# A change to a kernel

A Trainium2 kernel in raw Bass. Each change is traced through the code before it is run; then its result is given, and at the end why.

## The inputs

From the reference program:

~~~python
D_MODEL = 1024
BATCH = 1
SEQ = 1024
DEPTH = 1
DEC_BATCH = 8
DEC_SEQ = 4
PAST_LEN = 2048
PAGE_SIZE = 128
N_HEADS = 8
N_KV_HEADS = 2
HEAD_DIM = 64
Q_GROUP = N_HEADS // N_KV_HEADS
WINDOW = 128
ATTN_WIDTH = N_HEADS * HEAD_DIM
KV_WIDTH = N_KV_HEADS * HEAD_DIM
SGU_GROUPS = 4
SGU_WIDTH = D_MODEL // 2
SGU_GROUP_DIM = SGU_WIDTH // SGU_GROUPS
CHUNK = 128
N_GROUPS = 4
EXPERTS_PER_GROUP = 4
N_EXPERTS = N_GROUPS * EXPERTS_PER_GROUP
TOP_K = 2
D_EXPERT = 256
D_IN = ATTN_WIDTH + 2 * KV_WIDTH + 2 * SGU_WIDTH + 2 * D_MODEL
EPS = 1e-6
NEG_INF = -1e30
kernel_name = "hybrid_swa_sink_sgu_hmoe_step"
_drawn_inputs = setup_inputs
def setup_inputs(seed: int = 0) -> dict:
    key = jax.random.key(seed)
    ks = jax.random.split(key, 26)
    def nrm(k, shape, scale):
        return jax.random.normal(k, shape, jnp.float32) * scale
    cache_shape = (DEPTH, DEC_BATCH, WINDOW, N_KV_HEADS, HEAD_DIM)
    return {
        "x_prompt": nrm(ks[0], (BATCH, SEQ, D_MODEL), 1.0),
        "x_sample": nrm(ks[1], (DEC_BATCH, DEC_SEQ, D_MODEL), 1.0),
        "cache_k_win": nrm(ks[2], cache_shape, 1.0),
        "cache_v_win": nrm(ks[3], cache_shape, 1.0),
        "norm1_g": 1.0 + nrm(ks[4], (DEPTH, D_MODEL), 0.02),
        "w_in": nrm(ks[5], (DEPTH, D_MODEL, D_IN), D_MODEL ** -0.5),
        "q_norm_g": 1.0 + nrm(ks[6], (DEPTH, HEAD_DIM), 0.02),
        "k_norm_g": 1.0 + nrm(ks[7], (DEPTH, HEAD_DIM), 0.02),
        "attn_sinks": nrm(ks[8], (DEPTH, N_HEADS), 0.5),
        "ln_v_g": 1.0 + nrm(ks[9], (DEPTH, SGU_WIDTH), 0.02),
        "ln_v_b": nrm(ks[10], (DEPTH, SGU_WIDTH), 0.02),
        "w_spatial": nrm(ks[11], (DEPTH, SGU_GROUPS, CHUNK, CHUNK), 0.5 * CHUNK ** -0.5),
        "b_spatial": 1.0 + nrm(ks[12], (DEPTH, SGU_GROUPS, CHUNK), 0.1),
        "w_branch_a": nrm(ks[13], (DEPTH, ATTN_WIDTH, D_MODEL), ATTN_WIDTH ** -0.5),
        "w_branch_b": nrm(ks[14], (DEPTH, SGU_WIDTH, D_MODEL), SGU_WIDTH ** -0.5),
        "w_out": nrm(ks[15], (DEPTH, D_MODEL, D_MODEL), D_MODEL ** -0.5),
        "norm2_g": 1.0 + nrm(ks[16], (DEPTH, D_MODEL), 0.02),
        "w_router_group": nrm(ks[17], (DEPTH, D_MODEL, N_GROUPS), D_MODEL ** -0.5),
        "b_router_group": nrm(ks[18], (DEPTH, N_GROUPS), 0.01),
        "w_router_expert": nrm(ks[19], (DEPTH, D_MODEL, N_EXPERTS), D_MODEL ** -0.5),
        "b_router_expert": nrm(ks[20], (DEPTH, N_EXPERTS), 0.01),
        "w_exp_gate": nrm(ks[21], (DEPTH, N_EXPERTS, D_MODEL, D_EXPERT), D_MODEL ** -0.5),
        "w_exp_up": nrm(ks[22], (DEPTH, N_EXPERTS, D_MODEL, D_EXPERT), D_MODEL ** -0.5),
        "w_exp_down": nrm(ks[23], (DEPTH, N_EXPERTS, D_EXPERT, D_MODEL), D_EXPERT ** -0.5),
    }
def setup_inputs(seed=0):
    import zlib
    import numpy as np
    out = dict(_drawn_inputs(seed))
    spreads = {}
    factors = {'q_norm_g': 7.52,
     'k_norm_g': 2.701,
     'attn_sinks': 64.0,
     'ln_v_g': 24.016,
     'ln_v_b': 22.647,
     'b_router_group': 3.91,
     'b_router_expert': 12.592,
     'norm2_g': 3.42}
    for name, (base, spread) in spreads.items():
        noise = np.random.default_rng([zlib.crc32(name.encode()), seed]).standard_normal(out[name].shape)
        drawn = base * np.exp(spread * noise) if base else spread * noise
        out[name] = __import__('jax').numpy.asarray(drawn.astype(out[name].dtype))
    for name, factor in factors.items():
        out[name] = (out[name] * factor).astype(out[name].dtype)
    return out
~~~

## The kernel

This version passes the check below. Parts that the changes do not touch are left out, as marked.

~~~python
import math
from contextlib import ExitStack
import concourse.bass as bass
from concourse import mybir
F32 = mybir.dt.float32
F32R = mybir.dt.float32r
I32 = mybir.dt.int32
ALU = mybir.AluOpType
ACT = mybir.ActivationFunctionType
AX_X = mybir.AxisListType.X
P = 128
D = 1024
KD = D // P
SEQ = 1024
DEC_B, DEC_T = 8, 4
NS = DEC_B * DEC_T
NTOK = SEQ + NS
PT = SEQ // P
NT = PT + 1
# ... lines 20 to 23 left out
WIN = 128
NP = QKV // P
SG = 4
# ... lines 27 to 31 left out
OFF_GB = OFF_GA + D
TC = NTOK // 3
NG, EPG = 4, 4
NE = NG * EPG
NR = NG + NE
DE = 256
EPS = 1e-6
NEG = -1e30
SLOT = 128
# ... lines 41 to 46 stand in the diff
    return P if t < PT else NS
def toks(t):
    return slice(t * P, t * P + rows(t))
def product(eng, out, lhs, rhs, nk, first=True, last=True):
    for k in range(nk):
        lh, ll = lhs(k)
        rh, rl = rhs(k)
        eng.matmul(out, lh, rh, start=first and k == 0, stop=False)
        eng.matmul(out, lh, rl, start=False, stop=False)
        mm = eng.matmul(out, ll, rh, start=False, stop=last and k == nk - 1)
# ... lines 57 to 59 left out
def bank(psum, n):
    return psum[:, n, :]
class Step:
    def __init__(self, eng, sem):
        self.eng, self.sem, self.n = eng, sem, 0
    def did(self, ins):
        self.n += 1
        ins.then_inc(self.sem, 1)
        self.eng.wait_ge(self.sem, self.n)
class Flow:
    def __init__(self, sem, start=2):
        self.sem, self.start = sem, start
# ... lines 72 to 75 left out
    def wait(self, eng, n):
        eng.wait_ge(self.sem, self.after(n))
# ... lines 78 to 80 left out
def attention_phase(nc, io, keep, psum):
    ident, hT, oaT = keep["ident"], (keep["hT_hi"], keep["hT_lo"]), (keep["oaT_hi"], keep["oaT_lo"])
    SK = WIN + NS
    with ExitStack() as ctx:
        def sb(name, shape, dt=F32):
            return ctx.enter_context(nc.sbuf_tensor(name, shape, dt))
# ... lines 87 to 89 left out
        def sem(name):
            keep["used"].append(keep["early_semaphores"].enter_context(nc.semaphore("a_" + name)))
            return keep["used"][-1]
# ... lines 93 to 96 left out
        keep["mixT"] = mixT = keep["mixing"].enter_context(nc.sbuf_tensor("mixT", [P, SG, NTOK], F32))
# ... lines 98 to 203 left out
        def _(sp):
            def load_x(t):
                if t >= 2:
                    sp.wait_ge(x_normed, t - 1)
                sp.dma_start(x_in[0:rows(t), t % 2, :], io["x"][toks(t), :]).then_inc(x_came[t % 2], DMA)
# ... lines 209 to 269 left out
            sp.dma_start(io["new_vs"].rearrange("a b t g c -> (a b t) (g c)"), vs[0:NS, PT % 2, :]).then_inc(vs_stored, DMA)
            sp.wait_ge(vs_stored, DMA)
        @block.gpsimd
        def _(pool):
            step = Step(pool, pool_step)
            step.did(pool.memset(ident[:, :], 0.0))
            pool.affine_select(out=ident[:, :], in_=ident[:, :], compare_op=ALU.not_equal, fill=1.0, base=0,
                               pattern=[[-1, P]], channel_multiplier=1).then_inc(ident_made, 1)
# ... lines 278 to 281 left out
            pool.affine_select(out=mask[:, :], in_=mask[:, :], compare_op=ALU.is_ge, fill=NEG, base=WIN,
                               pattern=[[-1, 2 * WIN]], channel_multiplier=1).then_inc(masks_made, 1)
# ... lines 284 to 287 left out
            def h_low(t):
                for half in range(2):
                    pool.wait_ge(h_hi_made, 2 * t + half + 1)
                    ks = slice(4 * half, 4 * half + 4)
                    pool.tensor_tensor(hT[1][:, ks, toks(t)], h_raw[:, half, :, 0:rows(t)],
                                       hT[0][:, ks, toks(t)].bitcast(F32), ALU.subtract).then_inc(h_lo_made, 1)
# ... lines 294 to 302 left out
            def sample_mask(g):
# ... lines 304 to 310 left out
                pool.affine_select(out=new, in_=new, compare_op=ALU.is_ge, fill=NEG, base=0,
                                   pattern=[[-DEC_T, DEC_B], [-1, DEC_T]], channel_multiplier=1).then_inc(masks_made, 1)
# ... lines 313 to 333 left out
            pool.affine_select(out=w_mixT[:, :, :], in_=w_mixT[:, :, :], compare_op=ALU.is_ge, fill=0.0, base=0,
                               pattern=[[0, SG], [1, P]], channel_multiplier=-1).then_inc(mix_ready, 1)
            pool.wait_ge(mix_ready, 1)
            for t in range(NT):
# ... lines 338 to 342 left out
                if t == PT - 1:
# ... lines 344 to 346 left out
                    pool.affine_select(out=w_mixT_s[:, :, :], in_=w_mixT_s[:, :, :], compare_op=ALU.is_ge, fill=0.0, base=0,
                                       pattern=[[0, SG], [1, NS]], channel_multiplier=-1).then_inc(mix_ready, 1)
# ... lines 349 to 503 left out
        def _(pe):
# ... lines 505 to 578 left out
            def values(t, gp):
# ... lines 580 to 584 left out
                first = block_keys(t) // WIN
# ... lines 586 to 716 left out
        def _(dve):
# ... lines 718 to 723 left out
            def h_scale(t):
# ... lines 725 to 728 left out
                for half in range(2):
                    ks = slice(4 * half, 4 * half + 4)
                    dve.tensor_tensor(h_raw[:, half, :, 0:n],
                                      bank(psum, 6 + half).rearrange("p (k c) -> p k c", k=4)[:, :, 0:n],
                                      g1[:, ks].unsqueeze(2).broadcast_to([P, 4, n]), ALU.mult).then_inc(h_scaled, 1)
# ... lines 734 to 743 left out
            def k_scale(t):
# ... lines 745 to 748 left out
                dve.tensor_tensor(k_norm[0:n, :, :], z[0:n, AW:].rearrange("p (k d) -> p k d", d=HD),
                                  qkr[0:n, HEADS:].unsqueeze(2).broadcast_to([n, KV, HD]), ALU.mult).then_inc(k_normed, 1)
                if t == PT:
                    dve.wait_ge(k_out_stored, DMA)
                if t >= PT - 1:
                    dve.wait_ge(k_normed, t + 1)
                    dve.tensor_tensor(k_out[0:n, :, :], k_norm[0:n, :, :],
                                      k_gain[0:n, :].unsqueeze(1).broadcast_to([n, KV, HD]), ALU.mult).then_inc(k_out_made, 1)
# ... lines 757 to 782 left out
            def copy_pT(t, gp):
# ... lines 784 to 787 left out
                first = block_keys(t) // WIN
                dve.tensor_copy(pT[:, first:, :, :].rearrange("p a g c -> p (a g c)"),
                                psum[:, 6 + first:8, :].rearrange("p a c -> p (a c)")).then_inc(pT_copied, 1)
            def invert_dens(t):
# ... lines 792 to 796 left out
                dve.reciprocal(o_sb[:, :, :, :].rearrange("p g k d -> p (g k) d"),
                               rden[:, :, :].rearrange("p a n -> p (a n)").unsqueeze(2).broadcast_to([P, HEADS, HD])).then_inc(rd_made, 1)
# ... lines 799 to 802 left out
            def oa_low(t):
                dve.wait_ge(oa_hi_made, t + 1)
                src = o_n if t < PT else bank(psum, 4)
                dve.tensor_tensor(oaT[1][:, :, toks(t)],
                                  src.rearrange("p (k c) -> p k c", k=KE)[:, :, 0:rows(t)],
                                  oaT[0][:, :, toks(t)].bitcast(F32), ALU.subtract).then_inc(oa_lo_made, 1)
# ... lines 809 to 878 left out
            def add_bias(t):
                n = rows(t)
                dve.wait_ge(mixed, t + 1)
                out, sums = mixT[:, :, toks(t)], bank(psum, 6 + t % 2).rearrange("p (h i) -> p h i", h=SG)[:, :, 0:n]
                add = b_mix[:, :, :]
                if t == PT:
                    out, sums = (a.rearrange("p h (b t) -> p h b t", b=DEC_B) for a in (out, sums))
                    add = b_mix_s[:, :, :].unsqueeze(2).broadcast_to([P, SG, DEC_B, DEC_T])
                dve.tensor_tensor(out, sums, add, ALU.add).then_inc(mix_added, 1)
# ... lines 888 to 907 left out
            dve.tensor_scalar(ntop[:, :, 0:1], top[:, 0:KV].unsqueeze(2), -1.0, None, ALU.mult).then_inc(ss_ready, 1)
# ... lines 909 to 941 left out
        def sb(name, shape, dt=F32):
            return ctx.enter_context(nc.sbuf_tensor(name, shape, dt))
        def sem(name):
            return keep["semaphores"].enter_context(nc.semaphore("u_" + name))
# ... lines 946 to 1049 left out
def gates_phase(nc, io, keep, psum):
# ... lines 1051 to 1053 left out
    with ExitStack() as ctx:
        def sb(name, shape, dt=F32):
            return ctx.enter_context(nc.sbuf_tensor(name, shape, dt))
        def sem(name):
            return keep["semaphores"].enter_context(nc.semaphore("g_" + name))
# ... lines 1059 to 1139 left out
        def _(dve):
# ... lines 1141 to 1152 left out
            def step(q, d, ab):
# ... lines 1154 to 1157 left out
                for c in range(3):
# ... lines 1159 to 1163 left out
                    dve.tensor_tensor(out, bank(psum, pair(ab, c) + 1)[:, 0:TC].unsqueeze(1), gate[:, (ab + c) % 2, :].unsqueeze(1),
# ... lines 1165 to 1170 left out
def wait(eng, sem, n):
    if n > 0:
        eng.wait_ge(sem, n)
def routing_constants(nc, stack):
# ... lines 1175 to 1181 stand in the diff
def merge_moe_phase(nc, io, keep, psum):
    hT, ident, y, lg = (keep["hT_hi"], keep["hT_lo"]), keep["ident"], keep["y"], keep["lg"]
    h2 = keep["h2"]
    gu_flat, dn_raw = keep["gu_raw"], keep["dn_raw"]
    bias, consts, slot_wr = keep["bias"], keep["consts"], keep["slot_wr"]
    gather_at, scatter_at, step_plan = keep["gather_at"], keep["scatter_at"], keep["step_plan"]
# ... lines 1188 to 1190 left out
    HD2 = D // 2
    RING = 4
    with ExitStack() as ctx:
        def sb(name, shape, dt=F32):
            return ctx.enter_context(nc.sbuf_tensor(name, shape, dt))
        def sem(name):
            return keep["semaphores"].enter_context(nc.semaphore("x_" + name))
        g2, w_r = sb("g2_t", [P, KD]), sb("w_router", [P, KD, NR])
        square_sums = keep["square_sums"]
        merging = ExitStack()
# ... lines 1201 to 1205 left out
        g2_rows, squares = brief_sb("g2_rows", [P, D]), brief_sb("squares", [P, NT, P])
        yT = brief_sb("yT", [P, 2, NTOK])
        merging.close()
        dn_hi, dn_lo = sb("x_dn_hi", [P, 2, KF * D], F32R), sb("x_dn_lo", [P, 2, KF * D], F32R)
        sb("behind_dn", [P, 3 * 2 * KD * P + 2 * NTOK - 4 * KF * D])
        xT_lo = sb("x_xT_lo", [P, 2, KD, P], F32R)
        sb("behind_rows", [P, NT * P + D - 2 * KD * P])
# ... lines 1213 to 1217 left out
        token_room = yT[:, :, :].rearrange("p b n -> p (b n)")
# ... lines 1219 to 1228 left out
        yss, r2, g_top, pr_top, ratio, g_sum = (brief([NT]) for _ in range(6))
        logits = brief([NT, NR])
        g_exp, g_pick = brief([NT, NG]), brief([NT, NG])
        eq, e_sel = brief([NT, EPG]), brief([NT, EPG])
        sel4 = brief([NT, NG, EPG])
        e_top, wts = brief([2, NT]), brief([2, NT])
        e_pick = brief([2, NT, EPG])
        chosen = brief([2, NT, NG, EPG])
        before = brief([NE, NT + 1])
        over, place = brief([NE, NT]), brief([NE, NT])
        steps_of, step_end = brief([NE]), brief([NE])
        picked = brief([2, NT, NE])
        slot, slot_hi, slot_lo = brief([2, NT]), brief([2, NT]), brief([2, NT])
        slot_i, slot_hi_i, slot_lo_i = brief([2, NT], I32), brief([2, NT], I32), brief([2, NT], I32)
# ... lines 1243 to 1253 stand in the diff
        silu, hid = y[:, RING + 3, 0:DE], y[:, RING + 3, DE:2 * DE]
        const_in = sem("const_in")
        w_in, x_in = [sem("w_in_even"), sem("w_in_odd")], [sem("x_in_even"), sem("x_in_odd")]
        h2_hi, h2_lo, w_r_made, zeroed = sem("h2_hi"), sem("h2_lo"), sem("w_r_made"), sem("zeroed")
# ... lines 1258 to 1263 stand in the diff
        stored, hn_stored, gu_in, dn_in = keep["stored"], keep["hn_stored"], keep["gu_in"], keep["dn_in"]
# ... lines 1265 to 1271 stand in the diff
        passed = sem("passed")
        gu_hi_made, gu_lo_made = Flow(sem("gu_hi_made"), 4), Flow(sem("gu_lo_made"), 4)
# ... lines 1274 to 1282 left out
        def chunk(d):
            return slice(d * P, (d + 1) * P)
        def split(d):
            return keep["first_o"] if d == 0 else (w_hi[:, d % 2], w_lo[:, d % 2])
        def over_steps(eng, step, last):
            used = eng.value_load(step_plan[0:1, 0, PLANNED:PLANNED + 1], min_val=NE, max_val=MOST_STEPS)
            for s in range(RING):
                step(s, s)
            with eng.Fori(1, MOST_STEPS // RING) as i:
                with eng.If(i * RING + 1 <= used):
                    step(i * RING, 0)
                    for r in range(1, RING):
                        with eng.If(i * RING + (r + 1) <= used):
                            step(i * RING + r, r)
            last(used)
        def splits_of(eng, s):
            return eng.value_load(step_plan[0:1, 0, bass.ds(s, 1)], min_val=0, max_val=4 * NE - 1)
        def experts_of(eng, s):
            return eng.value_load(step_plan[0:1, 1, bass.ds(s, 1)], min_val=0, max_val=NE * NE - 1)
        def first(s):
            return isinstance(s, int) and s == 0
        def times(s, r):
            return (s - r) * (DMA // RING) + DMA
        @block.sync
        def _(sp):
# ... lines 1308 to 1313 left out
            def store(d):
                sp.wait_ge(y_copied, d + 1)
                sp.wait_ge(y_rest, d + 1)
                sp.dma_start(io["y"][0:SEQ, chunk(d)].rearrange("(t p) c -> p t c", p=P),
                             y[:, 0:PT, chunk(d)]).then_inc(keep["stored"], DMA)
# ... lines 1319 to 1321 left out
                sp.dma_start(io["hn"][SEQ:NTOK, chunk(d)], squares[0:NS, PT, :]).then_inc(keep["hn_stored"], DMA)
# ... lines 1323 to 1326 left out
            sp.dma_start(w_r[:, :, :], io["w_router"]).then_inc(const_in, DMA)
# ... lines 1328 to 1331 left out
            sp.dma_start(io["y"][NTOK:NTOK + SLOT, :].rearrange("n (k c) -> n k c", c=P),
                         consts["zeros"][:, :].unsqueeze(1).broadcast_to([P, KD, P])).then_inc(keep["stored"], DMA)
# ... lines 1334 to 1339 left out
            def load_up(i):
                gu_hi_made.wait(sp, 2 * i - 3)
                gu_lo_made.wait(sp, 2 * i - 3)
                sp.dma_start(gu_flat[:, i % 2], io["w_gu"][i], max_dma_last_dim=4 * D).then_inc(gu_in[i % 2], DMA)
            def load_down(i):
                dn_hi_made.wait(sp, i - 2)
                dn_lo_made.wait(sp, i - 2)
                sp.dma_start(dn_raw[:, i % 2], io["w_dn"][i], max_dma_last_dim=4 * D).then_inc(dn_in[i % 2], DMA)
            for d in range(KD):
# ... lines 1349 to 1358 left out
                if d in (1, 2):
                    sp.wait_ge(h2_lo, KD)
                    sp.dma_start(gu_flat[:, d - 1], io["w_gu"][d - 1], max_dma_last_dim=4 * D).then_inc(keep["gu_in"][d - 1], DMA)
                if d in (3, 4):
                    sp.dma_start(dn_raw[:, d - 3], io["w_dn"][d - 3], max_dma_last_dim=4 * D).then_inc(keep["dn_in"][d - 3], DMA)
            store(KD - 1)
            sp.dma_start(io["y"][SEQ:NTOK, :], y[0:NS, PT, :]).then_inc(keep["stored"], DMA)
# ... lines 1366 to 1372 left out
            for i in range(3, NE):
                landed(i)
                if i + 1 < NE:
                    load_up(i + 1)
                down_landed(i)
                if i + 1 < NE:
                    load_down(i + 1)
        @block.gpsimd
        def _(pool):
            step = Step(pool, pool_step)
            did = step.did
            c = consts
            kw = dict(allow_small_or_imprecise_dtypes=True)
# ... lines 1386 to 1389 left out
            did(pool.affine_select(out=c["lower"][:, :], in_=c["lower"][:, :], compare_op=ALU.is_ge, fill=0.0, base=-1,
                                   pattern=[[1, P]], channel_multiplier=-1))
            did(pool.iota(c["prio"][:, :], [[-1, EPG]], base=EPG, channel_multiplier=0, **kw))
# ... lines 1393 to 1399 stand in the diff
            did(pool.memset(c["away"][:, :], 0.0))
            for q in range(NS, P, 32):
                did(pool.memset(c["number"][q:q + 32, PT:NT], 0.0))
# ... lines 1403 to 1409 left out
            pool.sem_inc(at_made.sem, RING)
            pool.wait_ge(meaned, 1)
            pool.tensor_tensor(r2[:, :], yss[:, :], consts["minus_half"][:, :], ALU.pow).then_inc(rooted, 1)
            def gather(s, r):
                xT_made.wait(pool, 2 * (s - RING) + 1)
# ... lines 1415 to 1418 left out
            def scatter(s, j):
# ... lines 1420 to 1422 left out
                if not first(s):
# ... lines 1424 to 1427 left out
            def step(s, r):
                gather(s + RING, r)
                if not first(s):
                    scatter(s - 1, (r + 1) % 2)
            def last(used):
                in_loop = pool.value_load(step_plan[0:1, 1, PLANNED:PLANNED + 1], min_val=NE - 1, max_val=MOST_STEPS)
# ... lines 1434 to 1441 left out
                for r in range(RING):
                    pool.wait_ge(gathered[r], (used + (2 * RING - 1 - r)) // RING * DMA)
            pool.wait_ge(stored, DMA * (KD + 2))
            pool.wait_ge(hn_stored, DMA * 2 * KD)
            pool.wait_ge(gather_made, 1)
            for r in range(RING):
                pool.indirect_dma_start(xg[:, r, :], None, io["hn"], bass.IndirectOffsetOnAxis(gather_at[:, r:r + 1], 0)).then_inc(gathered[r], DMA)
                if r == 0:
                    pool.sem_inc(first_asked, 1)
            pool.wait_ge(slots_made, 1)
            over_steps(pool, step, last)
        @block.scalar
        def _(act):
# ... lines 1455 to 1458 left out
            def keep_y(d):
                act.wait_ge(turned, d + 1)
# ... lines 1461 to 1465 left out
                for b, t0, t1 in BANKS[0:2]:
                    ins = act.activation(y[:, t0:t1, chunk(d)], bank(psum, 5 + b).rearrange("p (t c) -> p t c", c=P), ACT.Copy)
# ... lines 1468 to 1504 left out
            def step(s, r):
# ... lines 1506 to 1511 left out
                act.activation(silu, bank(psum, 2 + j)[:, 0:DE], ACT.Silu, scale=slot_wr[:, 1, bass.ds(s, 1)]).then_inc(silu_made.sem, 1)
# ... lines 1513 to 1518 left out
                if not first(s):
# ... lines 1520 to 1536 left out
        def _(pe):
# ... lines 1538 to 1540 left out
            def term(d, c, k, first, last):
                part = slice(c * TC, (c + 1) * TC)
                hi, lo = split(d)
                return product(pe, bank(psum, c)[:, 0:TC], lambda _: (hi[:, k, :], lo[:, k, :]),
                               lambda _: (hT[0][:, k, part], hT[1][:, k, part]), 1, first, last)
# ... lines 1546 to 1550 left out
            def back(d):
# ... lines 1552 to 1554 left out
                wait(pe, y_rest, d)
                for b, t0, t1 in BANKS:
                    for t in range(t0, t1):
                        n = rows(t)
# ... lines 1559 to 1566 stand in the diff
                pe.wait_ge(h2_lo, k + 1)
                for c in range(3):
                    mm = term(0, c, k, k == 0, k == KD - 1)
# ... lines 1570 to 1588 left out
            def up(s, j, n):
                buf = bass.ds(n % 2, 1)
                hid_made.wait(pe, s - 2)
                for half in range(2):
# ... lines 1593 to 1597 left out
                    mm = product(pe, bank(psum, 2 + j), lambda k: (xT_hi[:, j, h + k, :], xT_lo[:, j, h + k, :]),
                                 lambda k: (gu_hi[:, buf, h + k], gu_lo[:, buf, h + k]), KH, first=half == 0, last=half == 1)
# ... lines 1600 to 1606 left out
            def down(s, n):
# ... lines 1608 to 1613 left out
                for half in range(2):
                    part = [slice(k * D + half * HD2, k * D + (half + 1) * HD2) for k in range(KF)]
# ... lines 1616 to 1618 left out
            def step(s, r):
                pair = experts_of(pe, s)
                up(s, r % 2, pair // NE)
                token_turn(s + 1, (r + 1) % RING)
                if not first(s):
                    down(s - 1, pair % NE)
                hidden_turn(s)
            pe.wait_ge(sums_ready, 1)
            width = NE * (NT + 1)
            pe.matmul(bank(psum, 0)[:, 0:width], consts["lower"][:, :], consts["marks"][:, 1:1 + width], start=True, stop=False)
            pe.matmul(bank(psum, 0)[:, 0:width], consts["ones"][:, :], before[:, :, :].rearrange("p e t -> p (e t)"),
                      start=False, stop=True).then_inc(sums_made, 1)
# ... lines 1631 to 1638 stand in the diff
            token_turn(0, 0)
            over_steps(pe, step, lambda used: down(used - 1, experts_of(pe, used) % NE))
        @block.vector
        def _(dve):
            dve.memset(lg[:, :, :], 0.0).then_inc(zeroed, 1)
# ... lines 1644 to 1648 left out
            def evict(d, c):
                part = slice(c * TC, (c + 1) * TC)
                dve.wait_ge(made, 3 * d + c + 1)
                if c == 0:
                    dve.wait_ge(x_in[d % 2], DMA * (d // 2 + 1))
# ... lines 1654 to 1665 stand in the diff
                wait(dve, gained, d)
                wait(dve, keep["hn_stored"], 2 * DMA * d)
                dve.tensor_tensor(squares[0:NS, PT, :], y[0:NS, PT, chunk(d)], y[0:NS, PT, chunk(d)], ALU.mult).then_inc(sample_squared, 1)
# ... lines 1669 to 1671 left out
            def gain(d):
                dve.wait_ge(y_copied, d + 1)
                dve.wait_ge(summed, d + 1)
                dve.tensor_tensor(squares[:, :, :], y[:, :, chunk(d)], g2_rows[:, chunk(d)].unsqueeze(1).broadcast_to([P, NT, P]),
# ... lines 1676 to 1680 left out
            dve.tensor_tensor(w_r[:, :, :], w_r[:, :, :], g2[:, :].unsqueeze(2).broadcast_to([P, KD, NR]), ALU.mult).then_inc(w_r_made, 1)
# ... lines 1682 to 1684 left out
            for d in range(KD):
                if d + 1 < KD:
                    weights(d + 1)
# ... lines 1688 to 1693 stand in the diff
                evict(d, 2)
            rest(KD - 1)
# ... lines 1696 to 1698 left out
            def tt(out, a, b, op):
                did(dve.tensor_tensor(out, a, b, op))
            def over_last(a, n):
                return a.unsqueeze(2).broadcast_to([P, NT, n])
            def first_top(out, values, top):
                tt(out, values, over_last(top, EPG), ALU.is_equal)
                tt(eq[:, :, :], out, consts["prio"][:, :].unsqueeze(1).broadcast_to([P, NT, EPG]), ALU.mult)
                did(dve.tensor_reduce(pr_top[:, :], eq[:, :, :], AX_X, ALU.max))
                tt(out, eq[:, :, :], over_last(pr_top[:, :], EPG), ALU.is_equal)
# ... lines 1708 to 1716 left out
            for f in (gu_lo_made, dn_lo_made, xT_lo_made, hid_made, hidT_lo_made):
                f.begin(dve)
# ... lines 1719 to 1725 stand in the diff
            gl = logits[:, :, 0:NG]
            el = logits[:, :, NG:].rearrange("p t (g e) -> p t g e", g=NG)
            did(dve.tensor_reduce(g_top[:, :], gl, AX_X, ALU.max))
            dve.tensor_tensor(g_exp[:, :, :], gl, over_last(g_top[:, :], NG), ALU.subtract).then_inc(g_shifted, 1)
            first_top(g_pick[:, :, :], gl, g_top[:, :])
            tt(sel4[:, :, :, :], el, g_pick[:, :, :].unsqueeze(3).broadcast_to([P, NT, NG, EPG]), ALU.mult)
            did(dve.tensor_reduce(e_sel[:, :, :], sel4[:, :, :, :].rearrange("p t g e -> p t e g"), AX_X, ALU.add))
            tt(g_pick[:, :, :], g_pick[:, :, :], over_last(consts["valid"][:, :], NG), ALU.mult)
# ... lines 1734 to 1739 left out
            for n in range(2):
                tt(chosen[:, n, :, :, :], g_pick[:, :, :].unsqueeze(3).broadcast_to([P, NT, NG, EPG]),
                   e_pick[:, n, :, :].unsqueeze(2).broadcast_to([P, NT, NG, EPG]), ALU.mult)
            picks = [chosen[:, n, :, :, :].rearrange("p t g e -> p e g t") for n in range(2)]
            marks = consts["marks"][:, 0:NE * (NT + 1)].rearrange("p (e g t) -> p e g t", e=EPG, g=NG)
            tt(marks[:, :, :, 1:NT + 1], picks[0], picks[1], ALU.add)
            dve.tensor_tensor_scan(before[:, :, :].rearrange("p e t -> p (e t)"), consts["starts"][:, :, :].rearrange("p e t -> p (e t)"),
                                   consts["marks"][:, 0:NE * (NT + 1)], 0.0, ALU.mult, ALU.add).then_inc(sums_ready, 1)
# ... lines 1748 to 1750 left out
            did(dve.tensor_scalar(wts[:, 0, :], ratio[:, :], 1.0, None, ALU.add))
            tt(wts[:, 0, :], wts[:, 0, :], g_sum[:, :], ALU.mult)
            did(dve.reciprocal(wts[:, 0, :], wts[:, 0, :]))
            tt(wts[:, 0, :], wts[:, 0, :], r2[:, :], ALU.mult)
            tt(wts[:, 1, :], wts[:, 0, :], ratio[:, :], ALU.mult)
            dve.wait_ge(sums_made, 1)
            sums = bank(psum, 0)[:, 0:NE * (NT + 1)].rearrange("p (e t) -> p e t", e=NE)
            tt(over[:, :, :], sums[:, :, NT:NT + 1].broadcast_to([P, NE, NT]),
               consts["limits"][:, :].unsqueeze(1).broadcast_to([P, NE, NT]), ALU.is_gt)
            did(dve.tensor_reduce(steps_of[:, :], over[:, :, :], AX_X, ALU.add))
            did(dve.tensor_tensor_scan(step_end[:, :], consts["ones"][:, 0:NE], steps_of[:, :], 0.0, ALU.mult, ALU.add))
            tt(steps_of[:, :], step_end[:, :], steps_of[:, :], ALU.subtract)
            did(dve.scalar_tensor_tensor(place[:, :, :], steps_of[:, :].unsqueeze(2).broadcast_to([P, NE, NT]), float(SLOT),
                                         sums[:, :, 0:NT], ALU.mult, ALU.add))
            for n in range(2):
                tt(picked[:, n, :, :].rearrange("p t (e g) -> p t e g", g=NG), place[:, :, :].rearrange("p (e g) t -> p t e g", g=NG),
# ... lines 1767 to 1771 left out
            did(dve.tensor_copy(slot_hi[:, :, :], slot_hi_i[:, :, :]))
            did(dve.tensor_copy(slot_lo[:, :, :], slot_lo_i[:, :, :]))
# ... lines 1774 to 1790 stand in the diff
            did(dve.memset(plan_f[:, :, :], 0.0))
            did(dve.scalar_tensor_tensor(is_new[:, 0:PLANNED - 1], expert_f[:, 0:PLANNED - 1], float(NE - 3), is_new[:, 0:PLANNED - 1],
                                         ALU.is_le, ALU.mult))
            did(dve.scalar_tensor_tensor(plan_f[:, 0, 0:PLANNED - 1], expert_f[:, 0:PLANNED - 1], 4.0, is_new[:, 0:PLANNED - 1],
                                         ALU.mult, ALU.add))
            did(dve.scalar_tensor_tensor(plan_f[:, 0, 1:PLANNED - 1], is_new[:, 0:PLANNED - 2], 2.0, plan_f[:, 0, 1:PLANNED - 1],
                                         ALU.mult, ALU.add))
            did(dve.scalar_tensor_tensor(plan_f[:, 1, 1:PLANNED], expert_f[:, 1:PLANNED], float(NE), expert_f[:, 0:PLANNED - 1],
                                         ALU.mult, ALU.add))
# ... lines 1800 to 1811 stand in the diff
                    xT_hi_made.wait(dve, 2 * s + half)
                    ks = slice(half * KH, (half + 1) * KH)
                    dve.tensor_tensor(xT_lo[:, j, ks, :].rearrange("p k c -> p (k c)"), bank(psum, half),
                                      xT_hi[:, j, ks, :].rearrange("p k c -> p (k c)").bitcast(F32),
                                      ALU.subtract).then_inc(xT_lo_made.sem, 1)
# ... lines 1817 to 1820 left out
            def step(s, r):
                j = r % 2
                if not first(s):
# ... lines 1824 to 1827 left out
                dve.scalar_tensor_tensor(hid, silu, slot_wr[:, 0, bass.ds(s, 1)], bank(psum, 2 + j)[:, DE:], ALU.mult,
                                         ALU.mult).then_inc(hid_made.sem, 1)
                tokens_low(s + 1, 1 - j)
# ... lines 1831 to 1833 left out
                if not first(s):
                    with dve.If(plan // 2 % 2 > 0):
                        down_low(plan // 4 + 1)
# ... lines 1837 to 1844 stand in the diff
            over_steps(dve, step, lambda used: hidden_low(used - 1))
def hybrid_layer(nc, io):
    with ExitStack() as ctx:
        def sb(stack, name, shape, dt=F32):
            return stack.enter_context(nc.sbuf_tensor(name, shape, dt))
        ctx.enter_context(nc.allow_non_contiguous_dma(reason="small per-row constants"))
        psum = ctx.enter_context(nc.psum_tensor("psum", [P, 8, 512], F32))
        keep = {"ident": sb(ctx, "ident", [P, P]), "semaphores": ctx}
        for name in ("gather_at", "scatter_at"):
            keep[name] = sb(ctx, name, [P, PLANNED], I32)
        keep["step_plan"] = sb(ctx, "step_plan", [P, 2, PLANNED + 1], I32)
        keep["slot_wr"] = sb(ctx, "slot_wr", [P, 2, PLANNED])
        keep["lg"] = sb(ctx, "lg", [P, NT, NR])
        with ExitStack() as dense:
            for name in ("hT_hi", "hT_lo"):
                keep[name] = sb(dense, name, [P, KD, NTOK], F32R)
            with ExitStack() as branches:
# ... lines 1862 to 1865 left out
                with ExitStack() as mixing:
# ... lines 1867 to 1874 left out
                        keep["behind_" + name] = flat[:, KE * NTOK:]
                    sgu_gate_phase(nc, io, keep, psum)
                room = dense.enter_context(nc.sbuf_tensor("room", [P, KD * NTOK], F32, side="right"))
# ... lines 1878 to 1883 stand in the diff
            keep["bias"] = sb(dense, "bias", [P, NR])
            keep["consts"] = routing_constants(nc, dense)
# ... lines 1886 to 1892 left out
_OUTS = {"y": (NTOK + SLOT, D), "new_k_p": (1, 1, WIN, KV, HD), "new_v_p": (1, 1, WIN, KV, HD),
         "new_k_s": (1, DEC_B, WIN, KV, HD), "new_v_s": (1, DEC_B, WIN, KV, HD),
         "new_vs": (1, DEC_B, DEC_T, SG, SW // SG)}
def kernel(**inputs):
# ... lines 1897 to 1900 left out
    arrays = {"in_x": np.concatenate([np.asarray(inputs["x_prompt"]).reshape(SEQ, D),
                                      np.asarray(inputs["x_sample"]).reshape(NS, D)])}
# ... lines 1903 to 1909 left out
    w_in[:, 0:AW] = w_in[:, 0:AW].reshape(D, KV, G, HD).transpose(0, 2, 1, 3).reshape(D, AW)
    w_a = np.asarray(inputs["w_branch_a"])[0].reshape(KV, G, HD, D).transpose(1, 0, 2, 3).reshape(AW, D)
# ... lines 1912 to 1917 left out
    pieces = [np.concatenate([w_in[:, off:off + D], w]) for off, w in ((OFF_GA, w_a), (OFF_GB, np.asarray(inputs["w_branch_b"])[0]))]
# ... lines 1919 to 1922 left out
    arrays["in_w_router"] = np.ascontiguousarray(w_router.reshape(KD, P, NR).transpose(1, 0, 2))
# ... lines 1924 to 1942 left out
~~~

## The check

Each version is built for the chip and then run in the instruction-level simulator with its race detector on. The run must end, and the outputs must be finite and agree with the reference within bounds. A version can fail by a data race, a semaphore race, a deadlock, NaN or inf, wrong values, a read of memory that it has not written, or a refusal by the build. The simulator fills memory that was never written with NaN and refuses most reads of bytes that still belong to an earlier tile.

## Change 1, to the kernel above

~~~diff
--- before.py
+++ after.py
@@ -41,6 +41,7 @@
 MOST_STEPS = (2 * NTOK + NE * (SLOT - 1)) // SLOT
 MOST_STEPS += MOST_STEPS % 2
 PLANNED = MOST_STEPS + 5
+EVEN = PLANNED + PLANNED % 2
 FAR = 1 << 20
 DMA = 16
 def rows(t):
@@ -1175,7 +1176,7 @@
     def sb(name, shape, dt=F32):
         return stack.enter_context(nc.sbuf_tensor("c_" + name, shape, dt))
     return {"lower": sb("lower", [P, P]), "ones": sb("ones", [P, P]), "slots": sb("slots", [P, P]),
-            "steps": sb("steps", [P, PLANNED]), "prio": sb("prio", [P, EPG]), "limits": sb("limits", [P, NT]),
+            "steps": sb("steps", [P, EVEN]), "prio": sb("prio", [P, EPG]), "limits": sb("limits", [P, NT]),
             "number": sb("number", [P, NT]), "valid": sb("valid", [P, NT]), "away": sb("away", [P, NT]),
             "spare": sb("spare", [P, 1]), "zeros": sb("zeros", [P, P]), "minus_half": sb("minus_half", [P, NT]),
             "starts": sb("starts", [P, NE, NT + 1]), "marks": sb("marks", [P, NE * (NT + 1) + 1])}
@@ -1243,11 +1244,10 @@
         empty, expert_f, is_new = brief([PLANNED]), brief([PLANNED]), brief([PLANNED])
         plan_f = brief([2, PLANNED + 1])
         y_behind = y[:, RING - 1:, :].rearrange("p t c -> p (t c)")
-        in_slot = y_behind[:, 0:2 * NT * P].rearrange("p (n t c) -> p n t c", n=2, t=NT)
-        in_step = y_behind[:, 2 * NT * P:2 * NT * P + 6 * NT * PLANNED].rearrange("p (n t v s) -> p n t v s", n=2, t=NT, v=3)
-        hot = y_behind[:, 2 * NT * P + 6 * NT * PLANNED:2 * NT * P + 8 * NT * PLANNED].rearrange("p (n t s) -> p n t s", n=2, t=NT)
-        ended = (y_behind[:, 2 * NT * P + 8 * NT * PLANNED:2 * NT * P + 8 * NT * PLANNED + PLANNED * NE]
-                 .rearrange("p (s e) -> p s e", e=NE))
+        in_slot, in_step = keep["in_slot"], keep["in_step"]
+        ended = y_behind[:, 2 * NT * (P + EVEN):2 * NT * (P + EVEN) + PLANNED * NE].rearrange("p (s e) -> p s e", e=NE)
+        factors = y_behind[:, 2 * NT * (P + EVEN) + PLANNED * NE:][:, 0:4 * NT * EVEN].rearrange("p (n t v s) -> p n t v s", n=2, t=NT, v=2)
+        hot = y_behind[:, 2 * NT * (P + EVEN) + PLANNED * NE + 4 * NT * EVEN:][:, 0:2 * NT * EVEN].rearrange("p (n t s) -> p n t s", n=2, t=NT)
         take_at, put_at = sb("take_at", [P, RING], I32), sb("put_at", [P, 2], I32)
         last_at = sb("last_at", [P, 1], I32)
         xg, out, last_out = y[:, 0:RING, :], y[:, RING:RING + 2, :], y[:, RING + 2, :]
@@ -1258,6 +1258,7 @@
         w_hi_made, w_lo_made = sem("w_hi_made"), sem("w_lo_made")
         made, evicted = sem("made"), sem("evicted")
         turned, routed = sem("turned"), sem("routed")
+        logits_added = sem("logits_added")
         y_copied, y_rest, squared, summed = sem("y_copied"), sem("y_rest"), sem("squared"), sem("summed")
         pool_step, zeros_made = sem("pool_step"), sem("zeros_made")
         sample_squared, gained = sem("sample_squared"), sem("gained")
@@ -1265,7 +1266,7 @@
         dve_step, meaned, rooted = sem("dve_step"), sem("meaned"), sem("rooted")
         g_shifted, g_exped, e_shifted, e_exped = sem("g_shifted"), sem("g_exped"), sem("e_shifted"), sem("e_exped")
         sums_ready, sums_made, found_made = sem("sums_ready"), sem("sums_made"), sem("found_made")
-        pairs_made, first_asked = sem("pairs_made"), sem("first_asked")
+        pairs_made, first_asked, factors_made = sem("pairs_made"), sem("first_asked"), sem("factors_made")
         gather_made, slots_made = sem("gather_made"), sem("slots_made")
         gu_landed, dn_landed = sem("gu_landed"), sem("dn_landed")
         gathered, added = [sem(f"gathered_{r}") for r in range(RING)], sem("added")
@@ -1393,7 +1394,7 @@
             did(pool.iota(c["limits"][:, :], [[SLOT, NT]], base=0, channel_multiplier=0, **kw))
             did(pool.memset(c["limits"][:, 0:1], -1.0))
             did(pool.iota(c["slots"][:, :], [[1, P]], base=0, channel_multiplier=0, **kw))
-            did(pool.iota(c["steps"][:, :], [[1, PLANNED]], base=0, channel_multiplier=0, **kw))
+            did(pool.iota(c["steps"][:, :], [[1, EVEN]], base=0, channel_multiplier=0, **kw))
             did(pool.iota(c["number"][:, :], [[P, NT]], base=1, channel_multiplier=1, **kw))
             did(pool.iota(c["spare"][:, :], [[1, 1]], base=NTOK + 1, channel_multiplier=1, **kw))
             did(pool.memset(c["valid"][:, :], 1.0))
@@ -1559,8 +1560,9 @@
                         mm = pe.transpose(bank(psum, 5 + b)[0:n, (t - t0) * P:(t - t0 + 1) * P], yT[:, j, toks(t)], ident[:, :])
                 mm.then_inc(turned, 1)
                 pe.wait_ge(w_r_made, 1)
+                wait(pe, logits_added, d)
                 for t in range(NT):
-                    mm = pe.matmul(bank(psum, 7)[0:rows(t), P + t * NR:P + (t + 1) * NR], yT[:, j, toks(t)], w_r[:, d, :],
+                    mm = pe.matmul(bank(psum, 3)[0:rows(t), t * NR:(t + 1) * NR], yT[:, j, toks(t)], w_r[:, d, :],
                                    start=True, stop=True)
                 mm.then_inc(routed, 1)
             for k in range(KD):
@@ -1631,8 +1633,14 @@
             for part, (n, t0, t1) in enumerate(SLOT_PARTS):
                 pe.wait_ge(pairs_made, part + 1)
                 for t in range(t0, t1):
-                    mm = pe.matmul(bank(psum, 1)[:, 0:3 * PLANNED], in_slot[:, n, t, :],
-                                   in_step[:, n, t, :, :].rearrange("p a s -> p (a s)"), start=n + t == 0,
+                    mm = pe.matmul(bank(psum, 1)[:, 0:EVEN], in_slot[:, n, t, :], in_step[:, n, t, :], start=n + t == 0,
+                                   stop=n == 1 and t == NT - 1)
+            mm.then_inc(found_made, 1)
+            pe.wait_ge(factors_made, 4)
+            for n in range(2):
+                for t in range(NT):
+                    mm = pe.matmul(bank(psum, 2)[:, 0:2 * EVEN], in_slot[:, n, t, :].bitcast(F32),
+                                   factors[:, n, t, :, :].rearrange("p a s -> p (a s)"), start=n + t == 0,
                                    stop=n == 1 and t == NT - 1)
             mm.then_inc(found_made, 1)
             pe.wait_ge(slots_made, 1)
@@ -1654,12 +1662,14 @@
                     wait(dve, routed, d - 1)
                 dve.tensor_tensor(yT[:, d % 2, part], bank(psum, c)[:, 0:TC], xT[:, d % 2, part], ALU.add).then_inc(evicted, 1)
             def rest(d):
+                dve.wait_ge(turned, d + 1)
+                dve.tensor_copy(y[0:NS, PT, chunk(d)], bank(psum, 7)[0:NS, 0:P]).then_inc(y_rest, 1)
+            def add_logits(d):
                 dve.wait_ge(routed, d + 1)
-                wait(dve, y_rest, d)
-                dve.tensor_copy(y[0:NS, PT, chunk(d)], bank(psum, 7)[0:NS, 0:P])
-                sums = bank(psum, 7)[:, P:P + NT * NR].rearrange("p (t r) -> p t r", r=NR)
+                wait(dve, logits_added, d)
+                sums = bank(psum, 3)[:, 0:NT * NR].rearrange("p (t r) -> p t r", r=NR)
                 dve.tensor_tensor(lg[:, 0:PT, :], lg[:, 0:PT, :], sums[:, 0:PT], ALU.add)
-                dve.tensor_tensor(lg[0:NS, PT, :], lg[0:NS, PT, :], sums[0:NS, PT], ALU.add).then_inc(y_rest, 1)
+                dve.tensor_tensor(lg[0:NS, PT, :], lg[0:NS, PT, :], sums[0:NS, PT], ALU.add).then_inc(logits_added, 1)
             def sum_squares(d):
                 dve.wait_ge(y_rest, d + 1)
                 wait(dve, summed, d)
@@ -1688,6 +1698,7 @@
                 evict(d, 0)
                 if d > 0:
                     rest(d - 1)
+                    add_logits(d - 1)
                     sum_squares(d - 1)
                     gain(d - 1)
                 evict(d, 1)
@@ -1719,7 +1730,9 @@
             dve.wait_ge(summed, KD)
             did(dve.tensor_reduce(yss[:, :], square_sums[:, :, :], AX_X, ALU.add))
             dve.tensor_scalar(yss[:, :], yss[:, :], 1.0 / D, EPS, ALU.mult, ALU.add).then_inc(meaned, 1)
+            add_logits(KD - 1)
             gain(KD - 1)
+            dve.wait_ge(logits_added, KD)
             dve.wait_ge(rooted, 1)
             tt(logits[:, :, :], lg[:, :, :], over_last(r2[:, :], NR), ALU.mult)
             tt(logits[:, :, :], logits[:, :, :], bias[:, :].unsqueeze(1).broadcast_to([P, NT, NR]), ALU.add)
@@ -1774,17 +1787,22 @@
             tt(slot_hi[:, :, :], slot_hi[:, :, :], consts["away"][:, :].unsqueeze(1).broadcast_to([P, 2, NT]), ALU.add)
             dve.wait_ge(stored, DMA * (KD + 2))
             dve.wait_ge(hn_stored, DMA * 2 * KD)
+            steps = consts["steps"][:, :].unsqueeze(1).broadcast_to([P, NT, EVEN])
             for n in range(2):
-                tt(hot[:, n, :, :], consts["steps"][:, :].unsqueeze(1).broadcast_to([P, NT, PLANNED]),
-                   over_last(slot_hi[:, n, :], PLANNED), ALU.is_equal)
-                for v, value in enumerate((consts["number"][:, :], wts[:, n, :], r2[:, :])):
-                    dve.tensor_tensor(in_step[:, n, :, v, :], hot[:, n, :, :], over_last(value, PLANNED), ALU.mult)
+                tt(hot[:, n, :, :], steps, over_last(slot_hi[:, n, :], EVEN), ALU.is_equal)
+                dve.tensor_tensor(in_step[:, n, :, :], hot[:, n, :, :], over_last(consts["number"][:, :], EVEN), ALU.mult)
                 for _, t0, t1 in [part for part in SLOT_PARTS if part[0] == n]:
                     dve.tensor_tensor(in_slot[:, n, t0:t1, :], consts["slots"][:, :].unsqueeze(1).broadcast_to([P, t1 - t0, P]),
                                       slot_lo[:, n, t0:t1].unsqueeze(2).broadcast_to([P, t1 - t0, P]),
                                       ALU.is_equal).then_inc(pairs_made, 1)
+            for n in range(2):
+                for v, value in enumerate((wts[:, n, :], r2[:, :])):
+                    dve.tensor_tensor(factors[:, n, :, v, :], hot[:, n, :, :], over_last(value, EVEN), ALU.mult).then_inc(factors_made, 1)
+            dve.wait_ge(found_made, 1)
+            number = bank(psum, 1)[:, 0:PLANNED]
+            dve.tensor_scalar(gather_at[:, :], number, -1.0, 0.0, ALU.add, ALU.max).then_inc(gather_made, 1)
             tt(ended[:, :, :], step_end[:, :].unsqueeze(1).broadcast_to([P, PLANNED, NE]),
-               consts["steps"][:, :].unsqueeze(2).broadcast_to([P, PLANNED, NE]), ALU.is_le)
+               consts["steps"][:, 0:PLANNED].unsqueeze(2).broadcast_to([P, PLANNED, NE]), ALU.is_le)
             did(dve.tensor_reduce(expert_f[:, :], ended[:, :, :], AX_X, ALU.add))
             did(dve.tensor_scalar(expert_f[:, :], expert_f[:, :], float(NE - 1), None, ALU.min))
             tt(is_new[:, 0:PLANNED - 1], expert_f[:, 1:PLANNED], expert_f[:, 0:PLANNED - 1], ALU.is_gt)
@@ -1800,12 +1818,10 @@
             did(dve.tensor_copy(plan_f[:, 0, PLANNED:PLANNED + 1], step_end[:, NE - 1:NE]))
             did(dve.tensor_scalar(plan_f[:, 1, PLANNED:PLANNED + 1], step_end[:, NE - 1:NE], -1.0, None, ALU.add))
             did(dve.tensor_copy(step_plan[:, :, :], plan_f[:, :, :]))
-            dve.wait_ge(found_made, 1)
-            found = bank(psum, 1)[:, 0:3 * PLANNED].rearrange("p (a s) -> p a s", a=3)
-            dve.tensor_scalar(gather_at[:, :], found[:, 0, :], -1.0, 0.0, ALU.add, ALU.max).then_inc(gather_made, 1)
-            did(dve.tensor_copy(slot_wr[:, :, :], found[:, 1:3, :]))
-            did(dve.tensor_scalar(empty[:, :], found[:, 0, :], 0.0, consts["spare"][:, 0:1], ALU.is_equal, ALU.mult))
-            tt(empty[:, :], empty[:, :], found[:, 0, :], ALU.add)
+            did(dve.tensor_scalar(empty[:, :], number, 0.0, consts["spare"][:, 0:1], ALU.is_equal, ALU.mult))
+            tt(empty[:, :], empty[:, :], number, ALU.add)
+            dve.wait_ge(found_made, 2)
+            did(dve.tensor_copy(slot_wr[:, :, :], bank(psum, 2)[:, 0:2 * EVEN].rearrange("p (a s) -> p a s", a=2)[:, :, 0:PLANNED]))
             dve.tensor_scalar(scatter_at[:, :], empty[:, :], -1.0, None, ALU.add).then_inc(slots_made, 1)
             def tokens_low(s, j):
                 for half in range(2):
@@ -1837,8 +1853,8 @@
             dve.wait_ge(first_asked, 1)
             for half in range(2):
                 up_low(0, half)
+            tokens_low(0, 0)
             down_low(0)
-            tokens_low(0, 0)
             for half in range(2):
                 up_low(1, half)
             down_low(1)
@@ -1878,6 +1894,10 @@
                 keep["h2"] = room[:, :].rearrange("p (k n) -> p k n", k=KD)
                 keep["gu_raw"] = room[:, 0:2 * KD * 2 * DE].rearrange("p (b n) -> p b n", b=2)
                 gates_phase(nc, io, keep, psum)
+            with ExitStack() as first:
+                sb(first, "ahead_of_in_slot", [P, 3 * D])
+                keep["in_slot"] = sb(first, "in_slot", [P, 2, NT, P], F32R)
+                keep["in_step"] = sb(first, "in_step", [P, 2, NT, EVEN], F32R)
             keep["y"] = sb(dense, "y", [P, NT, D])
             keep["square_sums"] = sb(dense, "square_sums", [P, NT, KD])
             keep["dn_raw"] = sb(dense, "dn_raw", [P, 2, DE // P * D])
~~~

### Trace

1. The diff, in order.
   - `EVEN` is new. NTOK=1056, so MOST_STEPS=(2112+2032)//128=32, PLANNED=37, EVEN=38.
   - `steps` becomes [P,38], and its iota widens to match.
   - `in_slot` and `in_step` come from `keep`. `ended`, `factors` and `hot` are new views of `y_behind`.
   - Semaphores `logits_added` and `factors_made` are new.
   - Router matmuls move from bank 7 to bank 3, behind a wait on `logits_added`.
   - The found product splits in two: F32R numbers into bank 1, then F32 factors into bank 2, each incrementing `found_made`.
   - `rest` splits into `rest` and `add_logits`, with a last `add_logits(KD-1)` after `meaned`.
   - DVE builds `factors` separately. `gather_at` is written after `found_made` 1, and `slot_wr` after `found_made` 2.
   - `tokens_low(0, 0)` and `down_low(0)` swap.
   - Three tensors are allocated in a short stack `first`, ahead of `y`.

2. Layout, in fp32 words per partition. `first` holds 3*1024=3072, then `in_slot` 2*9*128=2304 (3072..5376), then `in_step` 2*9*38=684 (5376..6060). The stack closes and `y`, 9*1024=9216 words, is allocated next from `dense`. With the same base, y[:, 3, :] is words 3072..4096. `y_behind` starts at row RING-1=3, also 3072. `ended` starts at 2*9*(128+38)=2988 words into it, which is exactly where `in_step` ends, and runs to 3580. `factors` is 4*9*38=1368, to 4948. `hot` is 684, to 5632. `y_behind` has 6*1024=6144 words, so all fit without mutual overlap. The aliasing with `y` is evidently the layout these offsets rely on.

3. Is `steps` written where it is read? The iota covers all 38 columns. `ended` takes 0:PLANNED, 37 columns, matching its [P,37,16] shape. Closed.

4. Bank 3 in the merge. `term` uses banks 0..2, and the transposes use 5..7. For d=0, `wait(pe, logits_added, 0)` is empty. The matmuls write 9*20=180 columns, then `routed` reaches 1. In trip d=1 DVE runs `rest(0)` and `add_logits(0)`; the latter waits `routed` 1 and brings `logits_added` to 1. The PE's next router write waits for 1. At d=7 the PE waits 7, supplied by `add_logits(6)`; the tail call supplies 8. All the matmuls have start=True and disjoint columns with nothing accumulated across them, so cleared has_written bits do no harm. Closed by `wait(pe, logits_added, d)`.

5. Bank 7 in the merge. `rest(d)` now waits `turned`, d+1, which is the last transpose's increment. The next transposes wait `y_rest` d. The router no longer writes bank 7, so DVE reading it during the router product does not collide. Closed.

6. Can the order of `add_logits` deadlock? `add_logits(d-1)` stands where the old `rest(d-1)` did its logits work and waits the same `routed` value. The new PE wait for `logits_added` d is met by `add_logits(d-1)`, in the same trip as the `rest(d-1)` that brings `y_rest` to d. For the last trip, `rest(7)` feeds `y_rest` and hence the sums, and `add_logits(7)` waits `routed` 8 and `logits_added` 7. No cycle in the printed lines. `dve.wait_ge(logits_added, KD)` precedes the read of `lg`. Closed.

7. The first found product. `in_slot` and `in_step` are F32R, with 38 moving columns. One product per slot is nonzero, since a slot holds one token. The numbers reach 1056; the Trainium skill does not say how many bits float32r keeps. This stays a small uncertainty on values. Bank 1 receives all 38 columns and `number` takes 37. Writer before reader: `pairs_made` follows the `in_slot` writes; `in_step[:, n]` is written just before on DVE and the queue is strict FIFO. As for whether the `pairs_made` increment covers the `in_step` write, DVE completes in FIFO order, and the old code's in_step writes also carried no increment of their own, so the mechanism is unaltered.

8. The second found product reads `in_slot[:, n, t, :].bitcast(F32)` and `factors`. Four `factors_made` increments occur (2 n by 2 v), matching `pe.wait_ge(factors_made, 4)`. Bank 2 gets 76 columns. DVE waits `found_made` 2 before copying 2 by 37 into `slot_wr`. `slots_made` follows, and later PE work on bank 2 waits `slots_made`. The PSUM side closes.

9. Is `in_slot` still intact while the second product reads it? The rows overlap the gather buffers: `xg = y[:, 0:RING, :]`, so xg[:, 3, :] is y row 3, words 3072..4096. Those are `in_slot[:, 0, 0:8, :]`, 8*128=1024 words. The pool code is:
   - `pool.wait_ge(stored, ...)`, `pool.wait_ge(hn_stored, ...)`, `pool.wait_ge(gather_made, 1)`;
   - then for r=0..3 `pool.indirect_dma_start(xg[:, r, :], ...)`, with `pool.wait_ge(slots_made, 1)` only after the loop.

   `gather_made` is incremented by DVE after `dve.wait_ge(found_made, 1)`, and that value comes from the end of the first product. Before the change the single `found_made` covered every read of `in_slot`. Now the PE goes on, after `factors_made` 4, to read `in_slot[:, 0, 0, :]` up to `in_slot[:, 0, 7, :]`, the bytes of xg row 3.

10. Does some other chain order them? The PE's completion of the second product is signalled only by `found_made` 2. DVE waits for it after `gather_made` has been incremented. The pool passes no wait on `found_made` 2 or on `slots_made` before gather r=3. In the other direction, `pe.wait_ge(factors_made, 4)` is satisfied by DVE before `gather_made`, so it does not hold the PE behind the gather either. The pool's `sem_inc(first_asked, 1)` orders nothing here. The r=3 DMA write and the PE reads for n=0, t=0..7 have no edge. The gather's queueing gives only likely lateness, not order: the Trainium skill's overview says engines run in parallel and synchronize only through semaphores. If the write lands early, selection rows are replaced by token data and the weights come out wrong. This is a data race.

11. Remaining regions. `factors` (4..6 rows in) overlaps `silu`/`hid` at y row 7, y_behind 4096..4608. Their first write, in act's step 0, consumes PE output made after `slots_made`, so it is ordered. `in_step` and `ended` lie in y rows 5 and 6, outside `xg`; `out` rows 4 and 5 are written only in steps.

12. The swap: `down_low(0)` needs the down weights, loaded without regard to `tokens_low`; `tokens_low(0, 0)` needs `xT_hi` from gather 0. Neither is shown needing the other, so no cycle appears.

13. Ranking. The unordered pair is gather r=3 against the second product's reads of `in_slot[:, 0, 0:8, :]`. It exists on every schedule and comes before any output. Wrong values would be only its consequence, and the float32r precision question is weaker. The forecast is that the race detector stops the run on y row 3 against `in_slot`.

Verdict before the run: it fails with a data race (chance of passing: 6 in 100).

### Result

The version failed with a data race.

~~~text
RaceCondition: Single-core race (core 0)
WRITE(y) without proper synchronization with prior op READ(in_slot) which is PE instruction #3878, but this WRITE is only synchronized with PE instructions through #3877. The current op is SDMA packets on SWDGE queue 0 (qPoolDynamic) engines 0,1,2,3,4,5,6,7,8,9,10,11,12,13,14,15 (#3 on engine 0).
Prior Instruction I-6801 :  PE Matmult wait:S[x_factors_made]>=4 out=[dt.float32@psum_set+1024:[[4096, 128], [1, 76]]] in=[dt.float32@y_set+6652:[[9216, 128], [1, 76]], dt.float32@in_slot_set:[[2304, 128], [1, 128]]] start_tensor_calc=True stop_tensor_calc=False tile_size=(128, 128) tile_position=(0, 0) 
Current Instruction I-4823 :  PL DMACopy out=[dt.float32@y_set+3072:[[9216, 128], [1, 1024]]] in=[dt.float32@hn_rows_set:[[1024, 1056], [1, 1024]], dt.int32@gather_at_set+3:[[37, 128], [1, 1]], R[Pool_last_index_4821]] queue=qPoolDynamic mode=Copy oob_is_err=True cce_op=AluOpType.bypass single_packet=False ant_dge_precooked=False  update:S[x_gathered_3]+=16
~~~

## Trying a fix

Steps 9 and 10 found it. PE matmul I-6801 is the second product's first read of `in_slot`. I-4823, with `x_gathered_3` and `gather_at_set+3`, is the r=3 gather into `y_set+3072`, the start of `in_slot`. Only that gather must wait for `found_made` 2.

~~~diff
--- before.py
+++ after.py
@@ -1447,4 +1447,6 @@
             pool.wait_ge(gather_made, 1)
             for r in range(RING):
+                if r == RING - 1:
+                    pool.wait_ge(found_made, 2)
                 pool.indirect_dma_start(xg[:, r, :], None, io["hn"], bass.IndirectOffsetOnAxis(gather_at[:, r:r + 1], 0)).then_inc(gathered[r], DMA)
                 if r == 0:
~~~

The second `found_made` increment sits on the last matmul that reads `in_slot`, so the r=3 gather follows them all. The PE reaches it through `factors_made` 4, supplied before `gather_made`, and `first_asked` rises at r=0, so no cycle appears. Rows 0 to 2 lie ahead of `in_slot`. What remains is a second fault behind the first: the precision of the F32R numbers, or left-out lines around the swapped `down_low(0)`. Chance of passing: 88 in 100.

The patched version passed the check.

The run confirms that one wait closes the reported pair and brings in no deadlock in the simulator; the patched version was not run on a chip. It cures the fault and holds back only the one gather that needs it. That gather also waits for the matmuls that read `in_slot[:, 0, 8, :]` and `in_slot[:, 1]`, which lie outside its row, because `found_made` 2 is the only signal of the second product. Gathers 0 to 2 keep their early start. The check passed with the `down_low(0)` swap in place, but no run tested that hunk alone. No other printed place needs the same mend.

## Why change 1 failed

A write that reuses a buffer must be ordered after the last read of the bytes that it overwrites. Before the change, one `found_made` followed every read of `in_slot`, and `gather_made` followed it, so the r=3 gather was ordered.

A chip run could be harmed (not run): the overview page of the Trainium skill says that engines synchronize only through semaphores and that unsynced access to the same memory is a real hazard. A landing before the second product has read those rows could corrupt the weights in `slot_wr`.

The trace in hindsight. The forecast was right, by the reported cause: steps 9 and 10 decided it. Step 11 has two slips. It says `factors` lies "4..6 rows in"; words 3580 to 4948 of `y_behind` are about 3.5 to 4.8 rows in, so y rows 6 and 7. It puts the first write of both `silu` and `hid` "in act's step 0"; `hid` is written by `dve.scalar_tensor_tensor(hid, silu, ...)`. Step 13 says that the racing pair comes before any output; that is false, since `new_vs` is stored in the attention phase and the pool waits on `stored`, which counts stores into `io["y"]`, before the gathers. The result bears out the common base that step 2 assumed. The pass of the patched version settles the float32r doubt of step 7 for the check only. Step 12 rests on left-out lines; the pass shows no deadlock from the swap.

To carry over. When one product is split in two and a semaphore that frees its operands fires after the first, check every buffer the second product still reads, aliases under another name included, against each write that the early signal releases.
